# A change to a kernel

A Trainium2 kernel in raw Bass for eight cores. Each change is traced through the code before it is run; then its result is given, and at the end why.

## The inputs

From the reference program:

~~~python
D_MODEL = 1024
BATCH = 8
SEQ = 2048
DEPTH = 1
DEC_BATCH = 8
DEC_SEQ = 64
PAST_LEN = 4096
CHUNK = 64
Q_BLOCK = 128
H_A = 4
DK_A = 64
DV_A = 2 * DK_A
W_A = H_A * DV_A
H_B = 4
DK_B = 128
DV_B = 128
W_B = H_B * DV_B
QK_A = H_A * 2 * DK_A
QK_B = H_B * DK_B
W_IN = 2 * QK_A + 2 * W_A + 2 * QK_B + 2 * W_B + 2 * D_MODEL
EPS = 1e-6
def setup_inputs(seed: int = 0) -> dict:
    key = jax.random.key(seed)
    ks = jax.random.split(key, 20)
    f32 = jnp.float32
    nrm = lambda k, shape: jax.random.normal(k, shape, f32)
    return {
        "x_prompt": nrm(ks[0], (BATCH, SEQ, D_MODEL)),
        "x_sample": nrm(ks[1], (DEC_BATCH, DEC_SEQ, D_MODEL)),
        "cache_k_diff": nrm(ks[2], (DEPTH, DEC_BATCH, PAST_LEN, H_A, 2, DK_A)),
        "cache_v_diff": nrm(ks[3], (DEPTH, DEC_BATCH, PAST_LEN, H_A, DV_A)),
        "state_ret": nrm(ks[4], (DEPTH, DEC_BATCH, H_B, DK_B, DV_B)),
        "norm_g": 1.0 + 0.02 * nrm(ks[5], (DEPTH, D_MODEL)),
        "w_in": nrm(ks[6], (DEPTH, D_MODEL, W_IN)) * D_MODEL ** -0.5,
        "b_gate": 0.01 * nrm(ks[7], (DEPTH, 2, D_MODEL)),
        "qn_g": 1.0 + 0.02 * nrm(ks[8], (DEPTH, DK_A)),
        "kn_g": 1.0 + 0.02 * nrm(ks[9], (DEPTH, DK_A)),
        "lam_q1": 0.1 * nrm(ks[10], (DEPTH, DK_A)),
        "lam_k1": 0.1 * nrm(ks[11], (DEPTH, DK_A)),
        "lam_q2": 0.1 * nrm(ks[12], (DEPTH, DK_A)),
        "lam_k2": 0.1 * nrm(ks[13], (DEPTH, DK_A)),
        "subln_g": 1.0 + 0.02 * nrm(ks[14], (DEPTH, DV_A)),
        "w_o_diff": nrm(ks[15], (DEPTH, W_A, D_MODEL)) * W_A ** -0.5,
        "w_o_ret": nrm(ks[16], (DEPTH, W_B, D_MODEL)) * W_B ** -0.5,
        "w_out": nrm(ks[17], (DEPTH, D_MODEL, D_MODEL)) * D_MODEL ** -0.5,
    }
~~~

## The kernel

This version passes the check below. Parts that the changes do not touch are left out, as marked.

~~~python
import math
from contextlib import ExitStack
import numpy as np
import concourse.bass as bass
import concourse.mybir as mybir
from concourse.bass_utils import run_bass_kernel_spmd
F32 = mybir.dt.float32
BF = mybir.dt.bfloat16
AF = mybir.ActivationFunctionType
ALU = mybir.AluOpType
AX = mybir.AxisListType
D = 1024
SEQ = 2048
NS = 64
# ... lines 15 to 22 left out
class Signals:
# ... lines 24 to 35 left out
    def up(self, name, *key, by=1):
        sem = self.sem(name)
        self.value[name] += by
        assert key not in self.at_key, key
        self.at_key[key] = (name, self.value[name])
        return sem
    def at(self, *key):
        if self.counted is None:
            return self.sem("uncounted"), 1
        name, value = self.counted[key]
        return self.sem(name), value
def blk_info(b):
# ... lines 48 to 54 stand in the diff
BLOCKS_B = list(range(9, 17))
def bias_cols():
    p = np.arange(128, dtype=np.float64)
    cols, index = [], {}
    for h in range(4):
        for m in range(-2, 16):
            index[("pp", h, m)] = len(cols)
            cols.append(SLOPES[h] * (p - 128.0 * m - 192.0))
        for j in range(32):
            index[("sp", h, j)] = len(cols)
            cols.append(SLOPES[h] * (128.0 * j + p - (PAST + 32.0)))
        index[("sd", h)] = len(cols)
        cols.append(SLOPES[h] * (p - 32.0))
    return np.stack(cols, axis=1).astype(np.float32), index
def const_tables():
    p = np.arange(128)[:, None]
    q = np.arange(128)[None, :]
    same, later = (p // 64) == (q // 64), (p // 64) > (q // 64)
# ... lines 73 to 76 left out
    for h in range(4):
        T[:, h, :] = np.where(later, NEG, np.where(same & (p > q), 2.0 * SLOPES[h] * (q - p), 0.0))
        ahead = np.where(p > q, 2.0 * (p - q) - 128.0, -128.0)
        Dm[:, h, :] = np.where(later, 0.0, np.exp(ahead * LOGG[h]))
# ... lines 81 to 86 stand in the diff
        self.nbank = {"p": 0, "f": 0, "c": 0}
    def add(self, *step):
        self.steps.append(step)
    def bank(self, kind):
        n = self.nbank[kind]
        self.nbank[kind] += 1
        return 2 + n % 4 if kind == "p" else 6 + n % 2
    def projections(self):
# ... lines 95 to 98 left out
        for b in range(3):
            self.add("proj", b, "q", self.bank("p"))
        self.add("xtr", 3, 1)
        for b in range(3):
            self.add("proj", b, "k", self.bank("p"))
        self.add("norm", 4)
        self.add("xtr", 4, 0)
        for b in range(3):
            self.add("proj", b, "v", self.bank("p"))
            self.add("qktr", b)
        for b in range(3, 17):
            if b + 2 <= 16:
                self.add("norm", b + 2)
            self.add("proj", b, "q", self.bank("p"))
            if b > 3:
                self.add("qktr", b - 1)
            self.add("proj", b, "k", self.bank("p"))
            if b + 2 <= 16:
# ... lines 117 to 136 stand in the diff
            if b:
# ... lines 138 to 239 stand in the diff
def make_plan():
    plan = Plan()
    plan.projections()
    plan.middle()
    plan.output()
    return plan.steps
def build_program():
    steps = make_plan()
    counted = None
    for _ in range(2):
        nc = bass.Bass("TRN2", target_bir_lowering=False)
        with ExitStack() as stack:
            sig = Signals(nc, stack, counted)
            bias_tab = _write_program(nc, sig, steps)
        counted = sig.at_key
    return nc, bias_tab
def _write_program(nc, sig, steps):
    bias_tab_np, BI = bias_cols()
    NBC = bias_tab_np.shape[1]
    up, at = sig.up, sig.at
    def din(name, shape):
        return nc.dram_tensor(name, list(shape), F32, kind="ExternalInput").ap()
    def dout(name, shape):
        return nc.dram_tensor(name, list(shape), F32, kind="ExternalOutput").ap()
# ... lines 264 to 299 left out
    KVQ = sb("KVQ", [128, 8192 + 16 * 520 + 8192], BF)
    OAB = sb("OAB", [128, 2 * 4 * NTOK], BF)
    TMP = sb("TMP", [128, 9216], BF)
# ... lines 303 to 336 left out
    V = KVQ[:, 8192:16512].rearrange("p (b h e) -> p b h e", b=16, h=4)
# ... lines 338 to 377 left out
    t2 = [ar2.take(384, F32) for _ in range(2)]
    tanh = ar2.take(512, F32)
    khat = ar2.take(512)
# ... lines 381 to 394 left out
    u2 = [ar2.take(512, F32) for _ in range(2)]
    yb.append(ar2.take(512, F32))
    def unit_keys(u, j):
        first = TILES[u[1]][0]
# ... lines 399 to 401 left out
    def tensor_program(e):
        emptied = {}
        passed = {}
        def need(*key):
            sem, value = at(*key)
            if passed.get(sem.name, 0) < value:
                e.wait_ge(sem, value)
                passed[sem.name] = value
# ... lines 410 to 413 left out
        def mm_tm(bk, b, Wt):
            c0, nt = blk_info(b)
# ... lines 416 to 427 left out
        def proj(b, what, bk):
            c0, nt = blk_info(b)
# ... lines 430 to 452 left out
        def scores(step, pair, pt):
# ... lines 454 to 457 left out
            if u[0] == "p":
                h = u[2]
                c0, nq = unit_keys(u, j)
                first = TILES[u[1]][0]
# ... lines 462 to 492 left out
        def values(step, pt, last):
            u, j = step
            p = ptile[pt]
            started = j == Plan.unit_steps(u)[0]
            if started:
                take(4, "out_sum", u)
                take(5, "out_sum", u)
            need("exp", u, j)
            if u[0] == "p":
                h = u[2]
                c0, nq = unit_keys(u, j)
                need("V", j)
                for c in range(2):
                    for qi in range(c0 // 128, nq // 128):
                        ins = e.matmul(banks[4 + c][:, qi * 129:(qi + 1) * 129],
                                       lhsT=p[:, c * 384 + qi * 128:c * 384 + (qi + 1) * 128], rhs=V[:, j - 1, h, 0:129],
                                       start=(started and qi == 0), stop=(last and qi == nq // 128 - 1),
                                       skip_group_check=True)
            elif u[1] < 8:
                need("vc", u[1])
                need("vc_ones")
                for h in range(4):
                    ins = e.matmul(banks[4 + h // 2][:, (h % 2) * 129:(h % 2 + 1) * 129],
                                   lhsT=p[:, h * 128:(h + 1) * 128], rhs=vc[:, j, h, 0:129],
                                   start=(started and h % 2 == 0), stop=(last and h % 2 == 1), skip_group_check=True)
            else:
                need("V", 0)
                for h in range(4):
                    ins = e.matmul(banks[4 + h // 2][:, (h % 2) * 129:(h % 2 + 1) * 129],
                                   lhsT=p[0:NS, h * 128:(h + 1) * 128], rhs=V_s[0:NS, h, 0:129], start=(h % 2 == 0),
                                   stop=(h % 2 == 1), skip_group_check=True)
            ins.then_inc(up("values_mm", "pv_mm", u, j), 1)
        def ct(g, i, bk):
# ... lines 526 to 532 left out
            ins.then_inc(up("fill_mm", "ct", g, i), 1)
        def za(b, bk):
# ... lines 535 to 538 left out
        def rq(g, h, bk):
            c0, nq = (0, NS) if g == 0 else (NS + 256 * (g - 1), 256)
# ... lines 541 to 546 left out
        def rk(b, bk):
# ... lines 548 to 550 left out
        def rv(b, bk):
# ... lines 552 to 554 left out
        def rz(b, bk):
# ... lines 556 to 558 left out
        def rt(b, bk):
# ... lines 560 to 568 left out
        def rs(b, bk):
# ... lines 570 to 577 left out
        def ru(b, bk):
# ... lines 579 to 585 left out
        def ro(b, bk):
# ... lines 587 to 599 left out
        def out_tr(bk, b, out, own):
            c0, nt = blk_info(b)
            for h in range(4):
                gated = own[0:nt, h * 128:(h + 1) * 128] if b == 0 else out[:, h, c0:c0 + 128]
                ins = e.transpose(out=banks_bf[bk][:, h * 128:h * 128 + nt], in_=gated, identity=ident[0:nt, 0:nt])
            return ins
        def rb(b, bk):
            take(bk, "obT", b)
            need("gated_b", b)
            out_tr(bk, b, obT, gate_s[1]).then_inc(up("fill_mm", "rb_mm", b), 1)
        def oa(b, bk):
# ... lines 611 to 617 stand in the diff
            need("w", "gate", fb // 2)
            cols = slice((fb % 2) * 128, (fb % 2) * 128 + 128)
            for c in range(8):
                ins = e.matmul(banks[base][:, 0:n], lhsT=Wgate[fb // 2][:, c, cols], rhs=XNT[:, c, c0:c0 + n],
                               start=(c == 0), stop=(c == 7))
            ins.then_inc(up("gate_mm", "ga_mm", fb, t), 1)
            take(base + 1, "tgb", fb, t)
            cols = slice(256 + (fb % 2) * 128, 256 + (fb % 2) * 128 + 128)
            for c in range(8):
# ... lines 627 to 632 stand in the diff
                need("w", "oab", i, fb // 4)
                for b in range(17):
                    if fb == 0 and blk_info(b)[0] < c0 + n and sum(blk_info(b)) > c0:
                        need("oaT" if i == 0 else "obT", b)
                for c in range(4):
                    ins = e.matmul(banks[base + 2 + i][:, 0:n], lhsT=Wt[fb // 4][:, c, cols], rhs=src[:, c, c0:c0 + n],
                                   start=(c == 0), stop=(c == 3))
                ins.then_inc(up("gate_mm", what + "_mm", fb, t), 1)
        def out(b, pair):
            c0, nt = blk_info(b)
            need("mT", 7, 2 if b in BLOCKS_A else 4)
            for half in range(2):
                take(2 * pair + half, "y", b, half)
                need("w", "out", half)
                for c in range(8):
                    ins = e.matmul(banks[2 * pair + half][0:nt, :], lhsT=mT[:, c, c0:c0 + nt],
# ... lines 649 to 655 stand in the diff
            if kind in do:
                do[kind](*args)
    tanh_order = [(s[0], s[1]) for s in steps if s[0] in ("za", "rz")]
    silu_key = {"za": "sza", "rz": "szb"}
    tanh_before = {tanh_order[i]: (silu_key[tanh_order[i - 1][0]], tanh_order[i - 1][1]) for i in range(1, 34)}
    exp_back = {scores_in[i]: scores_in[i - 3] for i in range(3, len(scores_in))}
    gate_order = [(s[1], s[2]) for s in steps if s[0] == "gate"]
    gate_back = {gate_order[i]: gate_order[i - 2] for i in range(2, len(gate_order))}
    out_order = [s[1] for s in steps if s[0] == "out"]
    normed_order = ["sf" if s[0] == "sf" else s[1] for s in steps
                    if s[0] == "sf" or (s[0] == "finish" and s[1][0] == "p")]
    def slot(u):
        return normed_order.index(u) % 2
    def scalar_program(e):
        state = {"sq": 0, "gate": 0}
# ... lines 671 to 684 left out
        def proj(b, what, bk):
            nt = blk_info(b)[1]
            if what == "v":
                e.wait_ge(*at("v_mm", b))
                if b >= 2:
                    e.wait_ge(*at("v_out", b - 2))
                    e.wait_ge(*at("V", b - 2))
# ... lines 692 to 715 left out
        def scores(step, pair, pt):
            u, j = step
            p = ptile[pt]
            two = psall[:, pair * 1024:(pair + 1) * 1024].rearrange("p (c n) -> p c n", c=2)
            if step in exp_back:
                e.wait_ge(*at("pv_mm", *exp_back[step]))
            e.wait_ge(*at("s_mm", u, j))
            if u[0] == "p":
                c0, nq = unit_keys(u, j)
                col = BI[("pp", u[2], TILES[u[1]][0] - j)]
                ins = e.activation(out=p[:, 0:768].rearrange("p (c n) -> p c n", c=2)[:, :, c0:nq], in_=two[:, :, c0:nq],
                                   func=AF.Exp, bias=btab[:, col:col + 1], scale=1.0)
            elif u[1] < 8:
                for h in range(4):
                    col = BI[("sp", h, 4 * u[1] + j)]
                    ins = e.activation(out=p[:, h * 128:(h + 1) * 128].rearrange("p (c n) -> p c n", c=2),
                                       in_=two[:, :, h * 64:(h + 1) * 64], func=AF.Exp, bias=btab[:, col:col + 1], scale=1.0)
            else:
                for h in range(4):
                    col = BI[("sd", h)]
                    ins = e.activation(out=p[0:NS, h * 128:(h + 1) * 128].rearrange("p (c n) -> p c n", c=2),
                                       in_=two[0:NS, :, h * 64:(h + 1) * 64], func=AF.Exp, bias=btab[0:NS, col:col + 1],
                                       scale=1.0)
            ins.then_inc(up("exp", "exp", u, j), 1)
# ... lines 740 to 746 left out
        def za(b, bk):
            gate_tanh("za", "za_mm", b, bk)
        def rz(b, bk):
            gate_tanh("rz", "rz_mm", b, bk)
        def rq(g, h, bk):
# ... lines 752 to 756 left out
            elif h == 0:
                e.wait_ge(*at("ro_mm", 2 * g - 2))
            e.activation(out=qbT[:, h, 0:nq], in_=banks[bk][:, 0:nq], func=AF.Copy).then_inc(up("qbT", "qbT", g, h), 1)
        def rv(b, bk):
# ... lines 761 to 765 left out
        def ro(b, bk):
            nt = blk_info(b)[1]
            e.wait_ge(*at("ro_mm", b))
            if b:
                e.wait_ge(*at("gated_b", b - 1))
            e.activation(out=oc[0][0:nt, :], in_=banks[bk][0:nt, 0:384], func=AF.Copy)
            e.activation(out=oc[1][0:nt, :], in_=banks[bk][0:nt, 384:512], func=AF.Copy).then_inc(up("oc", "oc", b), 1)
        def oa(b, bk):
            c0, nt = blk_info(b)
            e.wait_ge(*at("oa_mm", b))
            e.mul(out=oaT[:, :, c0:c0 + nt], in_=banks_bf[bk][:, 0:512].rearrange("p (h t) -> p h t", h=4)[:, :, 0:nt],
                  mul=gsub[:, 0:1]).then_inc(up("oaT", "oaT", b), 1)
        def gate(fb, t, half):
            n = OUT_TILES[t][1]
            i = state["gate"] % 2
# ... lines 781 to 787 stand in the diff
            e.activation(out=tga[i][:, 0:n], in_=banks[4 * half][:, 0:n], func=AF.Tanh, bias=bgh[:, fb:fb + 1],
                         scale=0.5).then_inc(up("gate", "tga", fb, t), 1)
            e.wait_ge(*at("gb_mm", fb, t))
            if (fb, t) in gate_back:
                e.wait_ge(*at("u2", *gate_back[(fb, t)]))
            e.activation(out=tgb[i][:, 0:n], in_=banks[4 * half + 1][:, 0:n], func=AF.Tanh, bias=bgh[:, 8 + fb:9 + fb],
                         scale=0.5).then_inc(up("gate", "tgb", fb, t), 1)
        do = {"norm": norm, "proj": proj, "qktr": qktr, "scores": scores, "za": za, "rz": rz, "rq": rq, "rv": rv,
              "ro": ro, "oa": oa, "gate": gate}
        e.wait_ge(*at("ssx"))
        e.activation(out=rsx[:, 17:18], in_=epscol[:, 0:1], func=AF.Ln)
        for kind, *args in steps:
            if kind in do:
                do[kind](*args)
    def vector_program(e):
        state = {"sq": 0, "gate": 0, "out": 0, "junk": None}
        for b in range(17):
            e.memset(V[:, b - 1, :, 128:129] if b else V_s[:, :, 128:129], 1.0)
# ... lines 806 to 840 left out
        def xtr(b, bk):
            c0, nt = blk_info(b)
            e.wait_ge(*at("x_tr", b))
            e.tensor_copy(out=XNT[:, :, c0:c0 + nt], in_=banks_bf[bk].rearrange("p (k t) -> p k t", k=8)[:, :, 0:nt]
                          ).then_inc(up("XNT", "XNT", b), 1)
        def proj(b, what, bk):
# ... lines 847 to 881 left out
        def silu(b, bk, own, out, th):
            c0, nt = blk_info(b)
# ... lines 884 to 887 left out
            return e.scalar_tensor_tensor(out=out[:, :, c0:c0 + 128], in0=tanh.rearrange("p (h d) -> p h d", h=4),
                                          scalar=1.0, in1=banks[bk].rearrange("p (h d) -> p h d", h=4), op0=ALU.add,
                                          op1=ALU.mult)
        def za(b, bk):
            silu(b, bk, gate_s[0], oaT, ("za_th", b)).then_inc(up("silu", "sza", b), 1)
        def rz(b, bk):
            silu(b, bk, gate_s[1], obT, ("rz_th", b)).then_inc(up("silu", "szb", b), 1)
        def rk(b, bk):
            nt = blk_info(b)[1]
            e.wait_ge(*at("rk_mm", b))
            if b == 0:
                e.wait_ge(*at("v_out", 15))
                e.wait_ge(*at("v_out", 16))
                e.wait_ge(*at("k_out", 15))
                e.wait_ge(*at("k_out", 16))
            else:
                e.wait_ge(*at("ru_mm", b - 1))
# ... lines 905 to 908 left out
        def rt(b, bk):
# ... lines 910 to 916 left out
        def rs(b, bk):
# ... lines 918 to 924 left out
        def ru(b, bk):
            e.wait_ge(*at("ru_mm", b))
            if b == 0:
                e.wait_ge(*at("Rb", 0))
            elif b == 1:
                e.wait_ge(*at("r_s_out"))
            elif b > 2:
                e.wait_ge(*at("Rb", b))
            if b == 1:
                e.tensor_copy(out=r32[:].rearrange("p h e -> p (h e)"), in_=banks[bk]).then_inc(up("r32", "r32", b), 1)
                return
            for h in range(4):
                ins = e.scalar_tensor_tensor(out=r32[:, h, :], in0=r32[:, h, :], scalar=math.exp(128 * LOGG[h]),
# ... lines 938 to 945 left out
        def ro(b, bk):
# ... lines 947 to 957 left out
        def gated_b(b):
            c0, nt = blk_info(b)
            e.wait_ge(*at("brs", b))
            for h in range(4):
                gated = gate_s[1][0:nt, h * 128:(h + 1) * 128] if b == 0 else obT[:, h, c0:c0 + 128]
                ins = e.scalar_tensor_tensor(out=gated, in0=och[h][0:nt, :], scalar=brs[0:nt, h:h + 1], in1=gated,
                                             op0=ALU.mult, op1=ALU.mult)
            ins.then_inc(up("b_norm", "gated_b", b), 1)
        def rb(b, bk):
            c0, nt = blk_info(b)
            e.wait_ge(*at("rb_mm", b))
            e.tensor_copy(out=obT[:, :, c0:c0 + nt],
                          in_=banks_bf[bk][:, 0:512].rearrange("p (h t) -> p h t", h=4)[:, :, 0:nt]
                          ).then_inc(up("obT", "obT", b), 1)
        def ct(g, i, bk):
            e.wait_ge(*at("ct", g, i))
# ... lines 974 to 977 left out
        def squares(u, o, n, nt):
            i = slot(u)
            if state["junk"]:
                e.wait_ge(*at(*state["junk"]))
            state["junk"] = ("oss", u)
            for m in range(n):
                ins = e.scalar_tensor_tensor(out=junk[0:nt, m, :], in0=o(m), scalar=1.0, in1=o(m), op0=ALU.mult, op1=ALU.mult,
                                             accum_out=oss[0:nt, i, m:m + 1])
            ins.then_inc(up("a_norm", "oss", u), 1)
        def gated_a(u):
            i = slot(u)
            e.wait_ge(*at("ors", u))
            if u == "sf":
# ... lines 991 to 994 left out
            else:
                for m, b in enumerate(TILES[u[1]]):
                    c0 = blk_info(b)[0]
                    gated = oaT[:, u[2], c0:c0 + 128]
                    ins = e.scalar_tensor_tensor(out=gated, in0=t2[i][:, m * 128:(m + 1) * 128],
                                                 scalar=ors[:, i, m:m + 1], in1=gated, op0=ALU.mult, op1=ALU.mult)
            ins.then_inc(up("a_norm", "gated_a", u), 1)
        def finish(u):
            if u[0] == "s":
                return finish_cache(u)
            t, h = u[1], u[2]
            blks = TILES[t]
            n = len(blks)
            e.wait_ge(*at("pv_mm", u, blks[-1]))
            i = slot(u)
            if normed_order.index(u) >= 2:
                e.wait_ge(*at("gated_a", normed_order[normed_order.index(u) - 2]))
            both = psall[:, 2048:3072].rearrange("p (c x) -> p c x", c=2)[:, :, 0:n * 129].rearrange(
                "p c (n e) -> p c n e", e=129)
            e.reciprocal(out=zinv[:, :, 0:n], in_=both[:, :, :, 128]).then_inc(up("a_norm", "zinv", u), 1)
            e.wait_ge(*at("zinv", u))
            t3 = t2[i][:, 0:n * 128].rearrange("p (n e) -> p n e", e=128)
            e.scalar_tensor_tensor(out=t3, in0=both[:, 1, :, 0:128], scalar=neglam[:, 0:1],
                                   in1=zinv[:, 1, 0:n].unsqueeze(2).to_broadcast([128, n, 128]), op0=ALU.mult, op1=ALU.mult
                                   ).then_inc(up("a_norm", "t2", u), 1)
            e.wait_ge(*at("t2", u))
            for m in range(n):
# ... lines 1022 to 1029 stand in the diff
            two = psall[:, 2048:3072].rearrange("p (c x) -> p c x", c=2)[:, :, 0:258]
            total = osum.rearrange("p (c h) e -> p c (h e)", c=2)
            if g == 0:
                e.tensor_copy(out=total, in_=two).then_inc(up("a_norm", "out_sum", u), 1)
# ... lines 1034 to 1047 left out
        def sf():
# ... lines 1049 to 1053 left out
            e.wait_ge(*at("gated_a", normed_order[normed_order.index("sf") - 2]))
            squares("sf", lambda m: osum[0:NS, m, 0:128], 4, NS)
        def gate(fb, t, half):
            n = OUT_TILES[t][1]
            i = state["gate"] % 2
            state["gate"] += 1
            for m, (th, u, what) in enumerate(((tga, u1, "u1"), (tgb, u2, "u2"))):
                e.wait_ge(*at(("tga", "tgb")[m], fb, t))
                e.wait_ge(*at(what + "_mm", fb, t))
                if (fb, t) in gate_back:
                    e.wait_ge(*at("mT", *gate_back[(fb, t)]))
                e.scalar_tensor_tensor(out=u[i][:, 0:n], in0=th[i][:, 0:n], scalar=1.0,
                                       in1=banks[4 * half + 2 + m][:, 0:n], op0=ALU.add, op1=ALU.mult
                                       ).then_inc(up("u", what, fb, t), 1)
        def out(b, pair):
# ... lines 1069 to 1072 left out
            for half in range(2):
                cs = slice(half * 512, (half + 1) * 512)
                if n >= 2:
                    e.wait_ge(*at("y_out", out_order[n - 2], half))
                e.wait_ge(*at("y_mm", b, half))
                e.scalar_tensor_tensor(out=yb[(2 * n + half) % 4][0:nt, :], in0=banks[2 * pair + half][0:nt, :], scalar=0.5,
# ... lines 1079 to 1085 stand in the diff
                do[kind](*args)
    def pool_program(e):
        state = {"gate": 0}
        def load(key, dst, src):
            e.dma_start(out=dst, in_=src).then_inc(up("ld_" + "_".join(map(str, key)), *key, by=16), 16)
        def cols(c0, n=512):
            return w_in.rearrange("(kc p) n -> p kc n", p=128)[:, :, c0:c0 + n]
        def half_cols(w, i):
            return w.rearrange("(k p) n -> p k n", p=128)[:, :, i * 512:(i + 1) * 512]
        def load_cache(g):
# ... lines 1096 to 1098 left out
            for i in range(4):
                key = ("vc", g) if i == 3 else ("vc_part", g, i)
                e.dma_start(out=vc[:, i, :, 0:128], in_=src[:, i]).then_inc(up("ld_vc", *key, by=16), 16)
        load(("ident",), ident[:], c_ident)
        for i, (what, Wt) in enumerate((("q", Wq), ("k", Wk), ("v", Wv), ("z", Wz))):
            for half in range(2):
                load(("w", what, half), Wt[:, 4 * half:4 * half + 4, :], cols(512 * i)[:, 4 * half:4 * half + 4, :])
        load(("Ttab",), Ttab[:].rearrange("p h c -> p (h c)"), c_T)
        for i, (what, Wt) in enumerate((("rq", Wrq), ("rk", Wrk), ("rv", Wrv), ("rz", Wrz))):
            load(("w", what, 0), Wt, cols(2048 + 512 * i))
        def proj(b, what, bk):
# ... lines 1110 to 1112 left out
            elif what == "v":
# ... lines 1114 to 1127 left out
        def values_out(b, nt):
# ... lines 1129 to 1131 left out
            dst = V_s[0:nt, :, 0:128] if b == 0 else V[:, b - 1, :, 0:128]
            e.tensor_copy(out=dst, in_=vfb[b % 2][0:nt, :].rearrange("p (h e) -> p h e", h=4)).then_inc(up("V", "V", b), 1)
# ... lines 1134 to 1139 left out
        def inverse_root(x, y, t, what, u):
# ... lines 1141 to 1144 left out
            for i in range(3):
# ... lines 1146 to 1152 left out
                key = (what, u) if i == 2 else (what + "_y", u, i)
                e.tensor_tensor(out=y, in0=y, in1=t, op=ALU.mult).then_inc(up("newton", *key), 1)
                e.wait_ge(*at(*key))
        def row_scale_a(u, n, nt):
            i = slot(u)
            e.wait_ge(*at("oss", u))
            if normed_order.index(u) >= 2:
                e.wait_ge(*at("gated_a", normed_order[normed_order.index(u) - 2]))
            e.tensor_scalar(out=oss[0:nt, i, 0:n], in0=oss[0:nt, i, 0:n], scalar1=128 * EPS, scalar2=None, op0=ALU.add
# ... lines 1162 to 1170 stand in the diff
            nt = blk_info(b)[1]
            e.wait_ge(*at("bss", b))
            if b:
                e.wait_ge(*at("gated_b", b - 1))
# ... lines 1175 to 1181 left out
        def values(step, pt, last):
            u, j = step
            if last and u[0] == "s" and u[1] < 7:
                e.wait_ge(*at("ct", u[1], 1))
                e.wait_ge(*at("pv_mm", u, j))
                load_cache(u[1] + 1)
        def ru(b, bk):
# ... lines 1189 to 1193 left out
        def rk(b, bk):
            if b == 0:
                for last in (15, 16):
                    e.wait_ge(*at("v_out", last))
                    e.wait_ge(*at("k_out", last))
                e.wait_ge(*at("r_in"))
                e.tensor_copy(out=Rb[0], in_=r32[:].rearrange("p h e -> p (h e)")).then_inc(up("Rb", "Rb", 0), 1)
        def load_gate(p):
            e.dma_start(out=Wgate[p][:, :, 0:256], in_=cols(4096 + 256 * p, 256)
                        ).then_inc(up("ld_gate%d" % p, "w_half", "gate", p, by=16), 16)
            e.dma_start(out=Wgate[p][:, :, 256:512], in_=cols(5120 + 256 * p, 256)
                        ).then_inc(up("ld_gate%d" % p, "w", "gate", p, by=16), 16)
        def load_gates0():
            e.wait_ge(*at("za_mm", [s[1] for s in steps if s[0] == "za"][-1]))
            load_gate(0)
        def rz(b, bk):
# ... lines 1210 to 1216 left out
        def gate(fb, t, half):
            n = OUT_TILES[t][1]
            c0 = OUT_TILES[t][0]
            i = state["gate"] % 2
# ... lines 1221 to 1227 stand in the diff
                i = 0
            e.wait_ge(*at("u1", fb, t))
# ... lines 1230 to 1236 stand in the diff
                do[kind](*args)
    def sync_program(e):
        state = {"out": 0}
        def load_x(b):
            nt = blk_info(b)[1]
            e.dma_start(out=xin[b % 4][0:nt, :], in_=rows(x_p, x_s, b)).then_inc(up("xin%d" % (b % 4), "xin", b, by=16), 16)
        def load_res(n):
            b = out_order[n]
# ... lines 1245 to 1255 left out
        for i, (dst, src) in enumerate(consts):
            key = ("consts",) if i == len(consts) - 1 else ("const", i)
            e.dma_start(out=dst, in_=src).then_inc(up("consts", *key, by=16), 16)
        tables = [(Dtab[:].rearrange("p h c -> p (h c)"), c_D), (zeta, c_zeta), (epsx, c_epsx)]
        for i, (dst, src) in enumerate(tables):
            key = ("tables",) if i == len(tables) - 1 else ("table", i)
            e.dma_start(out=dst, in_=src).then_inc(up("tables", *key, by=16), 16)
# ... lines 1263 to 1267 left out
        def proj(b, what, bk):
# ... lines 1269 to 1273 left out
            elif what == "v":
# ... lines 1275 to 1277 left out
        def ru(b, bk):
# ... lines 1279 to 1281 left out
            elif b == 16:
                e.wait_ge(*at("r32", 16))
                e.dma_start(out=r_p.rearrange("h d e -> d h e"), in_=r32[:]).then_inc(up("r_p_out", "r_p_out", by=16), 16)
        def finish(u):
            if u == ("s", 8):
                e.wait_ge(*at("s_scaled"))
                e.wait_ge(*at("ct", 7, 1))
                e.dma_start(out=shifted[0:NS, :].rearrange("p (h e) -> p h e", h=4), in_=osum[NS:128, :, 0:128]
                            ).then_inc(up("s_shifted", "s_shifted", by=16), 16)
        def gate(fb, t, half):
            if (fb, t) == gate_order[0]:
                e.wait_ge(*at("pv_mm", *last_step))
                load_res(0)
                load_res(1)
        def out(b, pair):
# ... lines 1297 to 1299 left out
            for half in range(2):
                e.wait_ge(*at("y", b, half))
                e.dma_start(out=rows(y_p, y_s, b)[:, half * 512:(half + 1) * 512], in_=yb[(2 * n + half) % 4][0:nt, :]
                            ).then_inc(up("y_out%d" % ((2 * n + half) % 4), "y_out", b, half, by=16), 16)
            if n + 2 < 17:
                load_res(n + 2)
        do = {"norm": norm, "proj": proj, "ru": ru, "finish": finish, "gate": gate, "out": out}
        for kind, *args in steps:
            if kind in do:
                do[kind](*args)
        for b in (15, 16):
            e.wait_ge(*at("v_out", b))
            e.wait_ge(*at("k_out", b))
            for half in range(2):
                e.wait_ge(*at("y_out", b, half))
        e.wait_ge(*at("r_s_out"))
        e.wait_ge(*at("r_p_out"))
    if sig.counted is not None:
        for name in sorted({name for name, _ in sig.counted.values()}):
            sig.sem(name)
# ... lines 1320 to 1331 left out
def kernel(x_prompt, x_sample, cache_k_diff, cache_v_diff, state_ret, norm_g, w_in, b_gate, qn_g, kn_g,
# ... lines 1333 to 1354 left out
    for b in range(8):
# ... lines 1356 to 1361 left out
        in_maps.append(m)
# ... lines 1363 to 1375 left out
~~~

## The check

Each version is built for the chip and then run in the instruction-level simulator with its race detector on. The run must end, and the outputs must be finite and agree with the reference within bounds. A version can fail by a data race, a semaphore race, a deadlock, NaN or inf, wrong values, a read of memory that it has not written, or a refusal by the build. The simulator fills memory that was never written with NaN and refuses most reads of bytes that still belong to an earlier tile.

## Change 1, to the kernel above

~~~diff
--- before.py
+++ after.py
@@ -48,7 +48,6 @@
     if b == 0:
         return 0, NS
     return NS + (b - 1) * 128, 128
-ORDER = [0, 1, 2, 3, 4, 5]
 TILES = [[1], [2, 3, 4], [5, 6, 7], [8, 9, 10], [11, 12, 13], [14, 15, 16]]
 OUT_TILES = [(0, 363), (363, 363), (726, 362), (1088, 512), (1600, 512)]
 BLOCKS_A = list(range(0, 9))
@@ -81,6 +80,18 @@
         zeta[:, h] = KSC * np.exp((127 - np.arange(128)) * LOGG[h])
         epsx[:, h] = 4.0 * EPS * np.exp(-2.0 * (np.arange(128) + 1) * LOGG[h])
     return T, Dm, zeta, epsx
+def unit_order():
+    order, g = [], 0
+    for long, short in ((5, 0), (4, 1), (3, 2)):
+        for h in range(4):
+            order.append(("p", long, h))
+            if g < 9:
+                order.append(("s", g))
+                g += 1
+            order.append(("p", short, h))
+    return order
+ROOT_US = 7.5
+BOUNDARY_US = 2.4
 class Plan:
     def __init__(self):
         self.steps = []
@@ -117,20 +128,17 @@
                 self.add("xtr", b + 2, b % 2)
             self.add("proj", b, "v", self.bank("p"))
         self.add("qktr", 16)
+    PE_US = {"za": 1.95, "rk": 1.95, "rv": 1.95, "rz": 1.95, "rq": 0.98, "ro": 0.5, "ct": 0.5}
+    ACT_US = {"za": 0.65, "rz": 0.65, "rv": 0.65, "rq": 0.45, "ro": 0.7, "oa": 0.6}
     def fill(self, kind, *args):
         self.add(kind, *args, self.bank("f"))
+        cost = self.fill_cost((kind, *args))
+        self.pe += cost
+        self.act = max(self.act, self.pe) + self.ACT_US.get(kind, 0.0)
     def middle(self):
-        units = [("p", t, h) for t in ORDER for h in range(4)]
-        cost = {u: sum(self.step_cost(u, j) for j in self.unit_steps(u)) for u in units}
-        whole = sum(cost.values())
-        order, done, g = [], 0.0, 0
-        for u in units:
-            order.append(u)
-            done += cost[u]
-            while g < 9 and done >= whole * (g + 1) / 9.6:
-                order.append(("s", g))
-                g += 1
-        seq = [(u, j) for u in order for j in self.unit_steps(u)]
+        seq = [(u, j) for u in unit_order() for j in self.unit_steps(u)]
+        whole = sum(self.step_cost(u, j) for u, j in seq)
+        entered = {}
         base = []
         for b in range(17):
             base.append(("rk", b))
@@ -138,102 +146,185 @@
                 base.append(("ro", b - 1))
             if b == 0 or b % 2:
                 base += [("rq", 0 if b == 0 else (b + 1) // 2, h) for h in range(4)]
-            base += [("rv", b), ("rt", b)]
-            if b:
-                base.append(("rb", b - 1))
-            base += [("rz", b), ("rs", b), ("ru", b)]
-        base += [("ro", 16), ("rb", 16)]
-        first = [("za", b) for b in TILES[ORDER[1]] + [0]]
-        whole_fill = sum(self.fill_cost(f) for f in base) + sum(self.fill_cost(("za", b)) for b in range(17))
-        whole = sum(self.step_cost(u, j) for u, j in seq)
-        filled, stepped = 0.0, 0.0
-        gates_out = set()
-        later = []
-        def settle(ready):
-            for item in [x for x in later if ready(x)]:
-                self.add(*item[1])
-                later.remove(item)
+            base += [("rv", b), ("rt", b), ("rz", b), ("rs", b), ("ru", b)]
+        base += [("ro", 16)]
+        gates = []
+        passed = 0.0
+        for n, (u, j) in enumerate(seq):
+            if u[0] == "p" and u[1] not in entered:
+                entered[u[1]] = n
+                gates += [(passed / whole, b) for b in TILES[u[1]]]
+            passed += self.step_cost(u, j)
+        gates.append((0.55, 0))
+        gates.sort()
+        whole_fill = sum(self.fill_cost(f) for f in base) + 17 * self.PE_US["za"]
+        self.pe = self.act = 0.0
+        ready, later, floats, exp_done = {}, [], [], {}
+        done_a, order_a = set(), []
+        filled = stepped = 0.0
+        heads_left = {t: 4 for t in range(len(TILES))}
+        def now():
+            return self.pe
+        def emit(item):
+            kind, u = item
+            later[:] = [x for x in later if x[1] != item]
+            self.add(*item)
+            if kind == "squares":
+                later.append((now() + ROOT_US, ("gated_a", u)))
+            elif kind == "gated_a":
+                done_a.add(u)
+                if u == "sf":
+                    floats.append((now() + 2.0, ("oa", 0)))
+                else:
+                    heads_left[u[1]] -= 1
+                    if heads_left[u[1]] == 0:
+                        floats.extend((now() + 2.0, ("oa", b)) for b in TILES[u[1]])
+            else:
+                floats.append((now() + 2.0, ("rb", u)))
+        def settle():
+            for due, item in sorted(later, key=lambda x: x[0]):
+                if due <= now():
+                    emit(item)
+        def settle_a(keep):
+            for u in order_a[:len(order_a) - keep]:
+                for kind in ("squares", "gated_a"):
+                    if any(x[1] == (kind, u) for x in later):
+                        emit((kind, u))
+        def settle_b(b):
+            if any(x[1] == ("gated_b", b) for x in later):
+                emit(("gated_b", b))
         def put(f):
             nonlocal filled
-            if f[0] in ("rb", "ro"):
-                settle(lambda x: x[1][0] == "gated_b")
-            elif f[0] == "oa":
-                settle(lambda x: x[1][0] == "gated_a" and (f[1] == 0) == (x[1][1] == "sf"))
-            if f[0] == "sf":
+            kind, b = f[0], f[1]
+            if kind == "sf":
+                settle_a(1)
                 self.add("sf")
-                later.append((n + 2, ("gated_a", "sf")))
+                order_a.append("sf")
+                later.append((now() + ROOT_US, ("gated_a", "sf")))
+                return
+            if kind == "ro":
+                if b:
+                    settle_b(b - 1)
+            self.fill(*f)
+            if kind in ("rk", "rt", "rs", "rv", "ru"):
+                ready[f] = now() + (3.5 if kind == "ru" else 1.7)
+            if kind == "ro":
+                later.append((now() + 2.0 + ROOT_US, ("gated_b", b)))
+            if kind == "za" and not gates:
+                self.add("load_gates0")
+            if kind not in ("oa", "rb"):
+                filled += self.fill_cost(f)
+        def after(f):
+            kind, b = f[0], f[1]
+            first = {"rt": [("rk", b)], "rs": [("rt", b)], "ru": [("rv", b)], "ro": [("rs", b), ("ru", b - 1)]}
+            return max([ready.get(x, 0.0) for x in first.get(kind, [])] + [0.0])
+        def next_gate():
+            b = gates.pop(0)[1]
+            put(("za", b))
+        def put_next():
+            settle()
+            share = stepped / whole
+            due = [x for x in floats if x[0] <= now()]
+            if due:
+                floats.remove(due[0])
+                put(due[0][1])
+            elif gates and gates[0][0] <= share + 0.04:
+                next_gate()
+            elif base and after(base[0]) <= now():
+                put(base.pop(0))
+            elif gates:
+                next_gate()
+            elif base:
+                put(base.pop(0))
             else:
-                self.fill(*f)
-            if f[0] == "ro":
-                later.append((n + 2, ("gated_b", f[1])))
-            filled += self.fill_cost(f)
-            if f[0] == "za":
-                gates_out.add(f[1])
-                if len(gates_out) == 17:
-                    self.add("load_gates0")
-        n = 0
-        for b in TILES[ORDER[0]]:
+                return False
+            return True
+        def scores(n):
+            u, j = seq[n]
+            self.add("scores", seq[n], n % 2, n % 3)
+            pe, act = self.step_parts(u, j)
+            self.pe += pe
+            self.act = max(self.act, self.pe + 0.2) + act
+            exp_done[n] = self.act + 0.2
+        for b in TILES[seq[0][0][1]]:
+            gates.remove((0.0, b))
             put(("za", b))
-        self.add("scores", seq[0], 0, 0)
+        scores(0)
         for n, (u, j) in enumerate(seq):
-            for ahead in (2, 3):
+            for ahead, i in ((3, 0), (2, 1)):
                 if n + ahead < len(seq):
                     u2, j2 = seq[n + ahead]
-                    if u2[0] == "s" and u2[1] < 8 and j2 == 0 and ahead == 3:
-                        self.fill("ct", u2[1], 0)
-                    if u2[0] == "s" and u2[1] < 8 and j2 == 0 and ahead == 2:
-                        self.fill("ct", u2[1], 1)
+                    if u2[0] == "s" and u2[1] < 8 and j2 == 0:
+                        self.fill("ct", u2[1], i)
             if n + 1 < len(seq):
-                self.add("scores", seq[n + 1], (n + 1) % 2, (n + 1) % 3)
+                scores(n + 1)
+            steps = self.unit_steps(u)
+            begun = now()
+            new = j == steps[0] and n > 0
+            while (filled < whole_fill * stepped / whole or (new and now() < begun + BOUNDARY_US)) and put_next():
+                pass
             stepped += self.step_cost(u, j)
-            settle(lambda x: x[0] <= n)
-            while filled < whole_fill * stepped / whole and (first or base):
-                put(first.pop(0) if first else base.pop(0))
-            last = j == self.unit_steps(u)[-1]
+            settle()
+            last = j == steps[-1]
             if last and u[0] == "p":
                 for b in TILES[u[1]]:
-                    if b not in gates_out:
-                        first.remove(("za", b))
+                    if any(x[1] == b for x in gates):
+                        gates[:] = [x for x in gates if x[1] != b]
                         put(("za", b))
+            self.pe = max(self.pe, exp_done[n])
             self.add("values", (u, j), n % 3, last)
+            self.pe += self.step_parts(u, j)[0]
             if last:
+                if u[0] == "p":
+                    settle_a(1)
+                    order_a.append(u)
                 self.add("finish", u)
                 if u[0] == "p":
-                    settle(lambda x: x[1][0] == "gated_a" and x[1][1] != "sf")
-                    later.append((n + 2, ("gated_a", u)))
-                if u == ("s", 8):
-                    first += [("sf",), ("oa", 0)]
-                if u[0] == "p" and u[2] == 0 and u[1] != ORDER[-1]:
-                    first += [("za", b) for b in TILES[ORDER[ORDER.index(u[1]) + 1]] if b not in gates_out and ("za", b) not in first]
-                if u[0] == "p" and u[2] == 3:
-                    first += [("oa", b) for b in TILES[u[1]]]
-        n += 9
-        settle(lambda x: True)
-        for f in first + base:
-            put(f)
-        settle(lambda x: True)
+                    later.append((now() + 2.5, ("squares", u)))
+                elif u[1] == 8:
+                    floats.append((now() + 6.0, ("sf", 0)))
+        first_gates = [(self.gate_order()[i], i) for i in range(2)]
+        while base or floats or later or gates:
+            settle()
+            if not put_next():
+                if first_gates:
+                    (fb, t), i = first_gates.pop(0)
+                    self.add("gate_in", fb, t, i)
+                    self.pe += 3.5
+                elif later:
+                    emit(min(later, key=lambda x: x[0])[1])
+                else:
+                    put(floats.pop(0)[1])
     @staticmethod
     def unit_steps(u):
         if u[0] == "s":
             return [0] if u[1] == 8 else [0, 1, 2, 3]
         return list(range(1, TILES[u[1]][-1] + 1))
     @staticmethod
+    def step_parts(u, j):
+        if u[0] == "s":
+            return 0.26, 1.3
+        n = len(TILES[u[1]]) - max(0, j - TILES[u[1]][0])
+        return 0.13 * n, 0.26 + 0.214 * n
+    @staticmethod
     def step_cost(u, j):
-        if u[0] == "s":
-            return 1.5
-        return 0.2 + 0.0018 * (len(TILES[u[1]]) * 128 - max(0, j - TILES[u[1]][0]) * 128)
+        return max(2 * Plan.step_parts(u, j)[0], Plan.step_parts(u, j)[1])
     @staticmethod
     def fill_cost(f):
-        whole = {"za": 1.73, "rk": 1.73, "rv": 1.73, "rz": 1.73, "rq": 0.87, "ro": 0.5}
-        cost = whole.get(f[0], 0.25)
-        return cost / 2 if f[0] == "rq" and f[1] == 0 else cost
+        cost = Plan.PE_US.get(f[0], 0.27)
+        return cost / 4 if f[0] == "rq" and f[1] == 0 else cost
+    PASSES = (((3, 4), BLOCKS_B), ((0, 1, 2), BLOCKS_A))
+    def gate_order(self):
+        return [(fb, t) for tiles, _ in self.PASSES for fb in range(8) for t in tiles]
     def output(self):
+        order = self.gate_order()
         n = 0
-        for tiles, blocks in (((0, 1, 2), BLOCKS_A), ((3, 4), BLOCKS_B)):
-            for fb in range(8):
-                for t in tiles:
-                    self.add("gate", fb, t, n % 2)
-                    n += 1
+        for tiles, blocks in self.PASSES:
+            for _ in range(8 * len(tiles)):
+                self.add("gate", *order[n], n % 2)
+                n += 1
+                if n + 1 < len(order):
+                    self.add("gate_in", *order[n + 1], (n + 1) % 2)
             for b in blocks:
                 self.add("out", b, self.nbank["c"] % 4)
                 self.nbank["c"] += 1
@@ -611,7 +702,7 @@
             take(bk, "oaT", b)
             need("gated_a", "sf" if b == 0 else ("p", (b + 1) // 3, 3))
             out_tr(bk, b, oaT, gate_s[0]).then_inc(up("fill_mm", "oa_mm", b), 1)
-        def gate(fb, t, half):
+        def gate_in(fb, t, half):
             c0, n = OUT_TILES[t]
             base = 4 * half
             take(base, "tga", fb, t)
@@ -627,6 +718,9 @@
                 ins = e.matmul(banks[base + 1][:, 0:n], lhsT=Wgate[fb // 2][:, c, cols], rhs=XNT[:, c, c0:c0 + n],
                                start=(c == 0), stop=(c == 7))
             ins.then_inc(up("gate_mm", "gb_mm", fb, t), 1)
+        def gate(fb, t, half):
+            c0, n = OUT_TILES[t]
+            base = 4 * half
             cols = slice((fb % 4) * 128, (fb % 4) * 128 + 128)
             for i, (what, Wt, src) in enumerate((("u1", Woa, oaT), ("u2", Wob, obT))):
                 take(base + 2 + i, what, fb, t)
@@ -649,7 +743,7 @@
                                    rhs=Wout[:, c, half * 512:(half + 1) * 512], start=(c == 0), stop=(c == 7))
                 ins.then_inc(up("y_mm", "y_mm", b, half), 1)
         do = {"xtr": xtr, "proj": proj, "qktr": qktr, "scores": scores, "values": values, "ct": ct, "za": za, "rq": rq,
-              "rk": rk, "rv": rv, "rz": rz, "rt": rt, "rs": rs, "ru": ru, "ro": ro, "rb": rb, "oa": oa, "gate": gate,
+              "rk": rk, "rv": rv, "rz": rz, "rt": rt, "rs": rs, "ru": ru, "ro": ro, "rb": rb, "oa": oa, "gate_in": gate_in, "gate": gate,
               "out": out}
         e.wait_ge(*at("ident"))
         for kind, *args in steps:
@@ -781,7 +875,7 @@
             state["gate"] += 1
             if state["gate"] == 1:
                 e.wait_ge(*at("obT", 16))
-                e.wait_ge(*at("gated_a", ("p", ORDER[-1], 3)))
+                e.wait_ge(*at("gated_a", normed_order[-1]))
             e.wait_ge(*at("ga_mm", fb, t))
             if (fb, t) in gate_back:
                 e.wait_ge(*at("u1", *gate_back[(fb, t)]))
@@ -1022,8 +1116,10 @@
                 ins = e.scalar_tensor_tensor(out=t3[:, m, :], in0=both[:, 0, m, 0:128], scalar=zinv[:, 0, m:m + 1],
                                              in1=t3[:, m, :], op0=ALU.mult, op1=ALU.add)
             ins.then_inc(up("a_norm", "out_sum", u), 1)
+        def squares_of(u):
+            i, n = slot(u), len(TILES[u[1]])
             e.wait_ge(*at("out_sum", u))
-            squares(u, lambda m: t3[:, m, :], n, 128)
+            squares(u, lambda m: t2[i][:, m * 128:(m + 1) * 128], n, 128)
         def finish_cache(u):
             g = u[1]
             e.wait_ge(*at("pv_mm", u, Plan.unit_steps(u)[-1]))
@@ -1079,7 +1175,7 @@
                                        in1=xres[n % 2][0:nt, cs], op0=ALU.mult, op1=ALU.add
                                        ).then_inc(up("y", "y", b, half), 1)
         do = {"norm": norm, "xtr": xtr, "proj": proj, "qktr": qktr, "za": za, "rz": rz, "rk": rk, "rt": rt, "rs": rs,
-              "ru": ru, "ro": ro, "rb": rb, "ct": ct, "finish": finish, "sf": sf, "gated_a": gated_a,
+              "ru": ru, "ro": ro, "rb": rb, "ct": ct, "finish": finish, "squares": squares_of, "sf": sf, "gated_a": gated_a,
               "gated_b": gated_b, "gate": gate, "out": out}
         for kind, *args in steps:
             if kind in do:
@@ -1162,9 +1258,8 @@
                             ).then_inc(up("newton", "oss_eps", u), 1)
             e.wait_ge(*at("oss_eps", u))
             inverse_root(oss[0:nt, i, 0:n], ors[0:nt, i, 0:n], nwt[0:nt, 0, 0:n], "ors", u)
-        def finish(u):
-            if u[0] == "p":
-                row_scale_a(u, len(TILES[u[1]]), 128)
+        def squares(u):
+            row_scale_a(u, len(TILES[u[1]]), 128)
         def sf():
             row_scale_a("sf", 4, NS)
         def ro(b, bk):
@@ -1221,7 +1316,7 @@
             state["gate"] += 1
             if state["gate"] == 1:
                 e.wait_ge(*at("ro_mm", 16))
-                e.wait_ge(*at("gated_a", ("p", ORDER[-1], 3)))
+                e.wait_ge(*at("gated_a", normed_order[-1]))
                 e.wait_ge(*at("obT", 16))
                 for i in range(2):
                     load(("w", "out", i), Wout[:, :, i * 512:(i + 1) * 512], half_cols(w_out, i))
@@ -1230,7 +1325,7 @@
             e.wait_ge(*at("u2", fb, t))
             e.tensor_tensor(out=mT[:, fb, c0:c0 + n], in0=u1[i][:, 0:n], in1=u2[i][:, 0:n], op=ALU.add
                             ).then_inc(up("mT", "mT", fb, t), 1)
-        do = {"proj": proj, "values": values, "rk": rk, "ru": ru, "finish": finish, "sf": sf, "ro": ro, "load_gates0": load_gates0,
+        do = {"proj": proj, "values": values, "rk": rk, "ru": ru, "squares": squares, "sf": sf, "ro": ro, "load_gates0": load_gates0,
               "rz": rz, "gate": gate}
         for kind, *args in steps:
             if kind in do:
~~~

### Trace

1. The diff, hunk by hunk.
 - `ORDER` goes; `unit_order()`, `ROOT_US` and `BOUNDARY_US` arrive.
 - `middle()` is rewritten: a host-side cost model places the fills (banks 6, 7), `squares`, `gated_a`, `gated_b`, `rb`, `oa`, and two early `gate_in` steps.
 - `output()` runs tiles (3, 4) with `BLOCKS_B` first, and runs `gate_in` ahead.
 - Tensor: `gate` splits into `gate_in` (banks 4·half, +1) and `gate` (banks +2, +3).
 - Scalar and pool: the first-gate wait becomes `normed_order[-1]`.
 - Vector: `squares_of` is cut out of `finish`. Pool: `row_scale_a` moves to `squares`.

2. Unit order. The first units are (p,5,0), (s,0), (p,0,0), (p,5,1). Tile 5 has steps 1 to 16, so `started` is true at j=1. Since j-1 is the V block, every V block is used and `need("V", j)` covers it. The first three `za` are blocks 14 to 16; `gates.remove((0.0, b))` finds them because `passed` is 0.0. Unit (s,8) follows (p,3,0), the ninth long unit. All six tiles and all nine cache units occur.

3. Does `ct` still come before its scores? (s,0) starts at n=16: `ct` 0 is added at trip 13, `ct` 1 at trip 14, scores 16 at trip 15. A long unit of 10 or more steps always precedes an s unit, so the lookahead never crosses another s unit. Pool `load_cache(g+1)` waits for `ct(g,1)` and `pv_mm`, both from earlier or equal steps.

4. Slots of `t2` and `oss`. Can `finish(u)` wait on a `gated_a` that vector has not yet been given? It waits for the entry two back in `normed_order`. Before it, `settle_a(1)` emits all of `order_a` but its last entry. With order_a = [u0, u1] at u2, u0's `squares` and `gated_a` go out first. The `sf` branch does the same before adding itself. `order_a` matches `normed_order`, since both append at `finish` or `sf`. This closes for vector and for pool's identical wait.

5. `squares_of` reads `t2[i][:, m*128:...]`, the bytes of `t3`, after `at("out_sum", u)`. Its late placement can put it after `finish` of the next unit, which has the other slot. `junk` is protected by `state["junk"]`. `gated_a` waits for `ors`, which pool makes after `oss`. The operand shapes are unchanged.

6. Are gate values ready for `gated_a`? The forced `za` at `last` comes before `values` and `finish`, so it precedes that unit's `squares` on vector. Block 0 is due at share 0.55, sf after about 0.7 of the work: key steps before (s,8) number 4·(16+1+13+4)+10 = 146 of 204. `za` 0 comes well before it.

7. The retention chain. `put(("ro", b))` first calls `settle_b(b-1)`, so the scalar and pool waits for `gated_b(b-1)` name earlier steps. `rz(b)` stays before `ro(b)`. `rb` is floated only when `gated_b` is emitted, so tensor's `need("gated_b", b)` has its producer. `rq(g)` waits for `ro_mm(2g-2)`; in the base list `ro(b-1)` precedes `rq((b+1)//2)`, which for b=3 is ro 2 and g=2.

8. Are both early `gate_in` steps always added? `output()` adds order[2] onward, so 0 and 1 must come from the tail. After `ro` 16 its `gated_b` is due 9.5 µs later, and 17 `oa` at 0.27 fill at most 4.6. If base ended sooner, the last unit's squares, root and float still leave 2.5 + 7.5 + 2 µs. Two pops of 3.5 fit. The emptying test also holds: a last `gated_b`, or a tile's fourth `gated_a`, always adds a float before `floats.pop(0)`.

9. Banks of the early `gate_in`. Half 0 takes banks 0, 1, last owned by scores; half 1 takes 4, 5, last owned by (p,2,3) through `out_sum`. Tail fills use 6, 7. `load_gates0` is added exactly once, at the `za` that empties `gates`, and waits on that step's `za_mm`. Nothing here waits forward.

10. Steady state: gate n, gate_in n+2, gate n+1. `gate_in` n+2 takes bank 4·half after `tga(n)`. Scalar makes `tga(n)` from `ga_mm(n)`, already issued, and `u1(n-2)`. gate_in 16 and 17 are issued before the `out` steps, and `out` takes banks 0, 1, 4, 5 among others. Does it wait on `tga(16)`, whose gate step is listed later? It does, but scalar has no `out` step: it runs on to gates 16 and 17, needing only `u1` and `u2` of 14 and 15. The banks empty, so no cycle forms. Gate 16's banks 2, 3 then wait for `y`.

11. Pass order. Tile 3 starts at 1088 = block 9, so `need("mT", 7, 4)` for `BLOCKS_B` names the last mT of the first pass. Gate fb=0 waits for the overlapping `oaT` and `obT` blocks. `gate_back` follows the step list.

12. The end of sync. It still waits for `y_out` of 15 and 16, but the last outputs are now 7 and 8 (n=15, 16). Those four stores have no final wait. No later instruction in the printed code touches `yb` or `y_p`, so no conflicting access is visible; stores already issued have their `y` wait. Earlier stores on each counter are ordered through vector's wait on `out_order[n - 2]`, so the older wait value stays unambiguous. The Trainium skill says a completion semaphore is what shows that DMA data has landed, so this is a real gap on a chip. In the simulator, which runs issued work to its end, it probably does no harm, though the printed lines do not settle that.

13. Left out: `gate_tanh`, the pool `rz` loads and the arena layout. Nothing printed contradicts them.

14. Weighing. No certain fault was found. The riskiest new access is `gate_in` into banks 0, 1, 4, 5 ahead of `out`, closed by `take(base, "tga", fb, t)` and by scalar's freedom to run ahead. The uncovered last stores remain the main doubt. The forecast is a pass.

Verdict before the run: it passes the check (chance of passing: 72 in 100).

### Result

The version failed with a data race.

~~~text
RaceCondition: Single-core race (core 0)
WRITE(TMP) without proper synchronization with prior op READ(TMP) which is Pool instruction #69, but this WRITE is only synchronized with Pool instructions through #68.
Prior Instruction I-10115 :  PL TensorCopy out=[dt.bfloat16@KVQ_set+15992:[[24704, 128], [130, 4], [1, 128]]] in=[dt.float32@TMP_set+2560:[[4608, 128], [1, 512]]]  update:S[V]++1
Current Instruction I-8496 : DVE TensorTensor out=[dt.bfloat16@TMP_set+4864:[[9216, 64], [1, 512]]] in=[dt.float32@psall_set+3584:[[4096, 64], [1, 512]], dt.float32@smalls_set:[[81, 64], [1, 4], [0, 128]]] op=AluOpType.mult  update:S[khat]++1
~~~

## Trying a fix

The message sets the vector engine's `khat` write for 64 partitions, `rk(0)`, against Pool's `V` copy. Output offset 15992 is 8192 + 15·520, so the copy is block 16 reading `vfb[0]`. The float32 read at 2560 covers bytes 10240 to 12287; the bf16 write at 4864 covers 9728 to 10751. `rk(0)` waits for `v_out` and `k_out` of 15 and 16, which are DMA reads, never for Pool's read.

In the old plan an earlier `gated_a`, through Pool's `ors`, likely supplied that order. `unit_order()` starts with a 16-step unit, so `rk(0)` now comes before any root.

A repair can wait for `V` 16 where the arena is reused. Scalar's first `za` gets the same wait, because `tanh`, and likely later scalar buffers, reuse that arena. Sync's closing waits also lag the new order, as step 12 found: they become `out_order[-2:]`.

~~~diff
--- before.py
+++ after.py
@@ -840,4 +840,6 @@
                          ).then_inc(up("tanh", what + "_th", b), 1)
         def za(b, bk):
+            if ("za", b) == tanh_order[0]:
+                e.wait_ge(*at("V", 16))
             gate_tanh("za", "za_mm", b, bk)
         def rz(b, bk):
@@ -991,4 +993,5 @@
             e.wait_ge(*at("rk_mm", b))
             if b == 0:
+                e.wait_ge(*at("V", 16))
                 e.wait_ge(*at("v_out", 15))
                 e.wait_ge(*at("v_out", 16))
@@ -1406,4 +1409,5 @@
             e.wait_ge(*at("v_out", b))
             e.wait_ge(*at("k_out", b))
+        for b in out_order[-2:]:
             for half in range(2):
                 e.wait_ge(*at("y_out", b, half))
~~~

Pool increments `V` 17 times in block order, so the wait for block 16 puts all its reads of `vfb` before the reuse. That copy depends only on projection work listed before `middle()`, so neither new wait can close a cycle. Both halves of the last two stores are now waited for. The remaining risk is another order that the old plan gave by accident, in a left-out buffer or wait, which this race stopped the run from reaching. Chance of passing: 66 in 100.

The patched version failed with a data race.

~~~text
RaceCondition: Single-core race (core 0)
WRITE(r32) without proper synchronization with prior op READ(r32) which is Pool instruction #126, but this WRITE is only synchronized with Pool instructions through #125.
Prior Instruction I-10230 :  PL TensorCopy out=[dt.bfloat16@TMP_set+7424:[[9216, 128], [1, 512]]] in=[dt.float32@r32_set:[[512, 128], [1, 512]]]  update:S[Rb]++1
Current Instruction I-8622 : DVE TensorScalarPtr out=[dt.float32@r32_set:[[512, 128], [1, 128]]] in=[dt.float32@r32_set:[[512, 128], [1, 128]], 0.01718302357081791, dt.float32@psall_set+3072:[[4096, 128], [1, 128]]] op0=AluOpType.mult reverse0=False op1=AluOpType.add reverse1=False apply_transpose=False is_tensor_scalar_addr=False is_scalar_tensor_tensor=True is_tensor_tensor_scan=False negate_second_output=False 
~~~

### A second try, on top of the first

The race on `khat` is gone, so the first patch held; another race that it hid now shows.

Pool's `Rb` copy, its #126, reads `r32`, and the vector engine's multiply-add overwrites it, ordered only through #125. Of the `ru` steps that reach this instruction, block 0 waits for `Rb` 0 and those with `b > 2` wait for `Rb` of their block; block 2 waits for none. Block 1's state is copied at Pool's `ru(1)`, likely under the key `("Rb", 2)`.

The old base list had `rb` 1 before `ru` 2, and `put` settled `gated_b(1)` first. That waits for Pool's root for `ro(1)`, queued behind the copy. Change 1 floats `rb`, and `ro(2)` settles `gated_b(1)` only after `ru(2)`.

A repair must order that read before block 2's write. Widening the guard does so independently of the plan.

~~~diff
--- before.py
+++ after.py
@@ -1026,5 +1026,5 @@
             elif b == 1:
                 e.wait_ge(*at("r_s_out"))
-            elif b > 2:
+            elif b > 1:
                 e.wait_ge(*at("Rb", b))
             if b == 1:
~~~

`ru(2)` now waits for the copy of the state that it overwrites, as every later block does. Pool needs only `r32` 1 and earlier listed work for that copy, so no cycle should form. The key for block 2 is in left-out lines, but the wait for later blocks implies its numbering, and `ro(2)` needs that state. The main risk is a third order that the floated `rb` or the late squares removed, in buffers whose waits are not printed. Chance of passing: 74 in 100.

The patched version passed the check.

The last run confirms the widened guard and finds neither race again, though the patched version was not run on a chip. Waiting for both copies cures the faults and keeps the new plan. Scalar's wait rests on a guess at the left-out arena, and that Pool's `ru(1)` makes `("Rb", 2)` is inferred from left-out lines. Neither Scalar's wait nor the closing waits were tested alone.

## Why change 1 failed

Every reader of a reused buffer must be ordered before another engine's write to it, by its own wait or through a chain of waits, the compute copy as well as the store; the code and the messages decide this. Before the change, `gated_a` of the tile 0 units stood ahead of `rk(0)`, and its wait for `ors` covered Pool work queued behind `V` 16. The Trainium skill calls the engines independent and unsynchronised access a real hazard, so a chip could convert partly overwritten values. That corruption was not run.

The trace in hindsight. No step visited `rk(0)`; step 7 followed only `ro`, `gated_b`, `rz`, `rb` and `rq`. Step 13 set the arena aside with "Nothing printed contradicts them". It was assumed that old waits survive a reordering. Step 14 then called `gate_in` the riskiest new access, while both accesses that failed were old ones: the `khat` write, moved earlier, and the `r32` write, no longer preceded by `gated_b(1)`.

The printed code hinted at the first gap, though only the message shows that `khat` shares bytes with `vfb[0]`. Scalar's `proj` waits for both `at("v_out", b - 2)` and `at("V", b - 2)` before reuse, while Vector's `rk(0)` listed only the stores of 15 and 16.

In the passing kernel `first` was emptied before `base`: the counted fills before `rk(0)` were `za` of blocks 0 to 7 and `oa` of blocks 1 to 4, 14.84 in its model. In the new plan, with `filled` at 5.85 after three `za`, the model puts `rk(0)` in the trip of j=9, before any `finish`. Tensor has then needed only `V` up to 8. Step 2 saw the new first unit but did not ask which waits moved behind `rk(0)`.

The second gap was printed too: `elif b > 2:` passes over block 2. Step 7 checked that each `gated_b` has its producer, but not which buffer reads the old place of `rb` had ordered.

Step 12's gap was real: the last blocks are 7 and 8, and the final waits named 15 and 16. The patched version waits for `out_order[-2:]`. Neither message reports that gap.

To carry over. When a change reorders work across engines, check each write into a reused buffer against every earlier reader of it, the compute copy as well as the store, and find the wait that covers each in the new order.
